# A change to a kernel

A Trainium2 kernel in raw Bass. Each change is traced through the code before it is run; then its result is given, and at the end why.

## The inputs

From the reference program:

~~~python
D_MODEL = 1024
BATCH = 1
SEQ = 512
DEPTH = 2
GRID_W = 64
CTX_LEN = 256
N_MIXERS = 4
HEAD_DIM = 64
ATTN_SCALE = HEAD_DIM ** -0.5
ROPE_THETA = 10000.0
NORM_EPS = 1e-6
Q_BLOCK = 128
N_MOD = 6
DA_HEADS = D_MODEL // (2 * HEAD_DIM)
NA_HEADS = D_MODEL // HEAD_DIM
NA_ROWS_MAX = 8
NA_COLS = 16
LRU_WIDTH = D_MODEL
LRU_BLOCK = 256
LRU_BLOCKS = LRU_WIDTH // LRU_BLOCK
LRU_CONV = 4
LRU_C = 8.0
GQA_Q_HEADS = D_MODEL // HEAD_DIM
GQA_KV_HEADS = GQA_Q_HEADS // 4
D_FF = 4 * D_MODEL
N_MIXERS_2 = 2
N_ATT_LAYERS = (DEPTH + 1) // 2
N_SSM_LAYERS = DEPTH // 2
ATT_HEADS = 16
ATT_KV_HEADS = 4
ATT_GROUP = ATT_HEADS // ATT_KV_HEADS
ATT_DIM = ATT_HEADS * HEAD_DIM
ATT_IN_DIM = ATT_DIM + 2 * ATT_KV_HEADS * HEAD_DIM
WINDOW = 128
BLOCK = 128
SPAN = BLOCK + 2 * WINDOW
ROPE_BASE = 10000.0
ROPE_AXIS_DIM = HEAD_DIM // 2
SSM_D_INNER = 2 * D_MODEL
SSM_HEAD_DIM = 64
SSM_HEADS = SSM_D_INNER // SSM_HEAD_DIM
SSM_GROUPS = 4
SSM_GROUP_HEADS = SSM_HEADS // SSM_GROUPS
def setup_inputs(seed=0):
    out = dict(first_inputs(seed))
    for name, value in second_inputs(seed + 1).items():
        if name != "x":
            out[name + "_2"] = value
    return out
def setup_inputs(seed=0):
    import zlib
    import numpy as np
    out = dict(_drawn_inputs(seed))
    spreads = {}
    factors = {'norm1_g': 8.0,
     'norm2_g': 4.361,
     'a_q_norm_g': 8.0,
     'a_k_norm_g': 8.0,
     'a_lambda_q1': 8.0,
     'a_lambda_k1': 8.0,
     'a_lambda_q2': 8.0,
     'a_lambda_k2': 8.0,
     'a_subln_g': 8.0,
     'b_q_norm_g': 8.0,
     'b_k_norm_g': 8.0,
     'b_rpb': 54.398,
     'ctx_2': 6.304,
     'c_ctx_2': 3.811,
     'b_mod_2': 3.087,
     'att_sink_2': 8.0,
     'ssm_conv_b_2': 8.0,
     'ssm_d_2': 8.0,
     'ssm_norm_g_2': 33.51}
    for name, (base, spread) in spreads.items():
        noise = np.random.default_rng([zlib.crc32(name.encode()), seed]).standard_normal(out[name].shape)
        drawn = base * np.exp(spread * noise) if base else spread * noise
        out[name] = jnp.asarray(drawn.astype(out[name].dtype))
    for name, factor in factors.items():
        out[name] = (out[name] * factor).astype(out[name].dtype)
    return out
~~~

## The kernel

This version passes the check below. Parts that the changes do not touch are left out, as marked.

~~~python
from contextlib import ExitStack, contextmanager
import numpy as np
import concourse.bass as bass
from concourse import mybir
P = 128
D = 1024
KD = D // P
LAT_TILES, CTX_TILES = 4, 2
TOK_TILES = LAT_TILES + CTX_TILES
N_LAT, N_CTX = LAT_TILES * P, CTX_TILES * P
N_TOK = N_LAT + N_CTX
GRID_W = 64
# ... lines 13 to 33 left out
AX = mybir.AxisListType
# ... lines 35 to 68 left out
def load_half(K, sp, g, h, src, first=False):
# ... lines 70 to 80 left out
def stream_loads(K, sp, stage, load_mod=None):
# ... lines 82 to 118 left out
        K.shared = block
        yield
        K.shared = None
        K.feed = None
# ... lines 123 to 145 left out
    def __init__(self, K, src, k_tiles, classes, gate, pairs=None):
# ... lines 147 to 153 left out
    def evacuated(self, K, pe, k, c=None):
# ... lines 155 to 166 left out
class Norm:
    def __init__(self, K, kind, tiles, out, rows=None, junk=None):
# ... lines 169 to 184 left out
        link = Chain(dve, K.dve_chain)
# ... lines 186 to 190 left out
    def normalise(self, K, dve):
# ... lines 192 to 199 left out
        if self.rows is not None:
# ... lines 201 to 205 left out
            ins = dve.scalar_tensor_tensor(self.out[:, t, :], self.out[:, t, :], K.rstd[:, t:t + 1], bias[:, :], ALU.mult, ALU.add)
# ... lines 207 to 227 left out
        link = Chain(act, K.act_chain)
# ... lines 229 to 250 left out
class Affine:
# ... lines 252 to 255 left out
    def step(self, K, dve, count):
        for i in range(self.i, min(self.i + count, 2 * self.n)):
# ... lines 258 to 262 left out
            else:
                dve.wait_ge(K.gained.h, self.ga0 + i - self.n + 1)
                ins = dve.tensor_tensor(K.x[:, t, :], K.x[:, t, :], self.bias[:, :], ALU.add)
# ... lines 266 to 268 left out
    feed, K.feed = K.feed, None
# ... lines 270 to 275 left out
    def __init__(self, K, stream, next_stream, chunked=False, unrolled=False):
# ... lines 277 to 296 left out
def gemm_stage(K, stream, nxt, k_tiles, tiles, evacuate, evac_on, hi_t=None, lo_t=None, hold=False, norm=None, affine=None, behind=None, turning=None,
               before_turns=False):
# ... lines 299 to 410 left out
    K.held = st.g0 + stream.count if hold else None
# ... lines 412 to 420 left out
def residual_add(K, pool, count, t, n, j):
    pool.wait_ge(K.scaled.h, count + 1)
    x = K.x[:, t, ds(n * SLAB_N, SLAB_N)]
    pool.tensor_tensor(x, x, K.scaled_buf[:, j % 2, :], ALU.add).then_inc(K.added.h, 1)
def mlp_stage(K, stream, nxt, tiles, mod=None, hold=False, norm=None):
# ... lines 426 to 440 left out
    def load_mod(sp, c, half, again=True):
# ... lines 442 to 450 left out
    def modulation_products(dve, c, half):
# ... lines 452 to 454 left out
        for k in range(half * SLAB_K, (half + 1) * SLAB_K):
            for cls in range(2):
# ... lines 457 to 459 left out
                else:
                    dve.wait_ge(K.mod_product.h, 2 * KD * c + (mp0 + 2 * (k - 1) + cls + 1))
                    ins = dve.scalar_tensor_tensor(acc, K.mod_wide[:, k, :], col, acc, ALU.mult, ALU.add)
                ins.then_inc(K.mod_product.h, 1)
    def modulation_sums(dve, c, cls):
        dve.wait_ge(K.mod_turned.h, 2 * c + (mt0 + cls + 1))
        dve.tensor_reduce(K.mod_sum[:, 0:MOD_W // P, cls:cls + 1].rearrange("p b x -> p (b x)"), mod_psum.rearrange("p (b j) -> p b j", j=P),
                          AX.X, ALU.add).then_inc(K.mod_summed.h, 1)
# ... lines 468 to 630 left out
    K.held = st.g0 + 2 * chunks if hold and not st.last else None
# ... lines 632 to 646 left out
def operand_stage(K, src, k_tiles, ctx, dst_hi, dst_lo, scale=None, bias=None, norm=None, affine=None, feat=None, gate=None, gate_scale=1.0,
# ... lines 648 to 654 left out
    held, K.held = K.held, None
# ... lines 656 to 659 left out
    def lo_parts(dve):
        for k in range(k_tiles):
# ... lines 662 to 669 left out
            if pairs is not None and k + 2 < k_tiles:
                pairs.pair(K, dve, k + 2)
# ... lines 672 to 738 left out
        K.feed = Feed(fl0, operand=operand) if late is None else LateFeed(fl0, operand, late, K.scale_done.n)
# ... lines 740 to 753 left out
def mod_sums(K, dve, psum, blocks):
    return dve.tensor_reduce(K.mod_sum[:, 0:blocks, :], psum[:, 0:blocks * P].rearrange("p (b j x) -> p b x j", j=4, x=32)[:, :, 0:2, :],
                             AX.X, ALU.add)
def mod_add(K, dve, layer, n0, count):
    b_at = (1 + layer // 2) * P + (layer % 2) * 6 * KD
    return dve.tensor_tensor(K.modT_all[:, ds(n0 + layer * 6 * KD, count), :], K.mod_sum[:, 0:count, :],
                             K.vecs[:, ds(n0 + b_at, count)].unsqueeze(2).to_broadcast([P, count, 2]), ALU.add)
class LateRows:
# ... lines 762 to 778 left out
    def sums(self, K, dve, part):
        link = Chain(dve, K.dve_chain)
# ... lines 781 to 785 left out
        link(dve.tensor_scalar(K.mod_scale[:, half, :], K.modT[:, KD + part * SLAB_K:KD + (part + 1) * SLAB_K, :], 1.0, None, ALU.add))
# ... lines 787 to 805 left out
        if j == 0:
            pe.wait_ge(K.feat_lo.h, self.lo + kk + 1)
        if kk == 0 and j in (2, 4):
            self.operand.evacuated(K, pe, j // 2)
def clear_stage(K):
    with engines(K) as block:
        @block.gpsimd
        def _(pool):
            pool.memset(K.rel_table[:, :, :], 0.0).then_inc(K.cleared.h, 1)
            pool.memset(K.eps6[:, :], NORM_EPS)
            pool.memset(K.eps5[:, :], LN_EPS)
            pool.memset(K.eps_ln[:, :], LN_EPS / ALPHA ** 2)
            pool.memset(K.one[:, :], 1.0).then_inc(K.cleared.h, 1)
            for s in K.credited:
                pool.sem_inc(s.h, CREDIT)
def start_stage(K, x, ctx, first, w_mod, groups, rpb, lambdas, norm):
    nc = K.nc
    blocks = 4
    rows = w_mod.rearrange("(k p) n -> p k n", p=P)
    ld0 = [s.n for s in K.mod_loaded]
    us0, tr0, cn0, sm0, ro0, mt0, dc0 = (s.n for s in (K.mod_used, K.turned, K.c_done, K.small_loaded, K.row_out, K.mod_turned,
                                                       K.dve_chain))
    n_vectors = sum(len(g) for g in groups)
    ac0 = K.act_chain.n
    late = LateRows(K, us0, ro0, mt0, ld0)
    def mod_block(eng, b):
        eng.dma_start(K.mod_first[b % 3][:, :, :], rows[:, :, b * SLAB_N:(b + 1) * SLAB_N]).then_inc(K.mod_loaded[b].h, 16)
    with engines(K) as block:
        @block.sync
        def _(sp):
            sp.dma_start(K.ident[:, :], K.c_ident).then_inc(K.ident_loaded.h, 16)
            for g, vectors in enumerate(groups):
                row = 0
                for v in vectors:
                    n = v.shape[0] // P
                    sp.dma_start(K.vec_in[row:row + n, g, :], v.rearrange("(k p) -> k p", p=P)).then_inc(K.small_loaded.h, 16)
                    row += n
            for i, v in enumerate(lambdas):
                sp.dma_start(K.lam_in[:, i, :], v.partition_broadcast(P)).then_inc(K.lam_loaded.h, 16)
            sp.wait_ge(K.cleared.h, 1)
            sp.dma_start(K.rel_table[:, 1:1 + REL_ROWS, REL_AT:REL_AT + REL_COLS], rpb).then_inc(K.rel_loaded.h, 16)
            sp.wait_ge(K.inputs_loaded.h, 32)
            load_half(K, sp, 0, 0, first.half(0, 0), first=True)
            mod_block(sp, 2)
            mod_block(sp, 1)
            sp.wait_ge(K.dve_chain.h, dc0 + 6)
            sp.dma_start(K.rel_dram.rearrange("(h r c) -> h r c", r=REL_ROWS + 2, c=P), K.rel_table[:, :, :]).then_inc(K.rel_loaded.h, 16)
            sp.wait_ge(K.mod_used.h, us0 + 1)
            mod_block(sp, 3)
            sp.wait_ge(K.std_done.h, norm.sd0 + norm.n)
            load_half(K, sp, 0, 1, first.half(0, 1), first=True)
            for h in range(2):
                load_half(K, sp, 1, h, first.half(1, h))
        @block.scalar
        def _(act):
            act.dma_start(K.x[:, 0:LAT_TILES, :], x.rearrange("(t p) n -> p t n", p=P)).then_inc(K.inputs_loaded.h, 16)
            act.dma_start(K.x[:, LAT_TILES:TOK_TILES, :], ctx.rearrange("(t p) n -> p t n", p=P)).then_inc(K.inputs_loaded.h, 16)
            mod_block(act, 0)
            act.preload_act_table(ACT.Exp)
            act.wait_ge(K.c_done.h, cn0 + 1)
            act.activation(K.cexp[:, :], K.vecs[:, 0:4 * KD], ACT.Exp, scale=-1.0).then_inc(K.c_done.h, 1)
            act.wait_ge(K.dve_chain.h, dc0 + 4)
            act.activation(K.lam_sum[:, :], K.lam_sum[:, :], ACT.Exp).then_inc(K.act_chain.h, 1)
            K.act_chain.n += 1
            act.wait_ge(K.inputs_loaded.h, 32)
            act.wait_ge(K.cleared.h, 2)
            norm.roots(K, act)
            late.copies(K, act, 0)
        @block.vector
        def _(dve):
            link = Chain(dve, K.dve_chain)
            dve.memset(K.psum[:, 0:4, :], 0.0)
            dve.wait_ge(K.turned.h, tr0 + 1)
            for g, vectors in enumerate(groups):
                n = sum(v.shape[0] for v in vectors) // P
                ins = dve.tensor_copy(K.vecs[:, g * P:g * P + n], K.bank[7][:, g * P:g * P + n])
            ins.then_inc(K.c_done.h, 1)
            dve.wait_ge(K.c_done.h, cn0 + 2)
            dve.memset(K.bank[7][:, 2 * P:4 * P], 0.0)
            link(dve.tensor_scalar(K.cexp[:, :], K.cexp[:, :], 1.0, None, ALU.add))
            link(dve.reciprocal(K.cexp[:, :], K.cexp[:, :]))
            for block_i in range(2):
                at = slice(block_i * 2 * KD, (block_i + 1) * 2 * KD)
# ... lines 889 to 895 left out
            link(dve.tensor_reduce(K.lam_sum[:, :], v[:, :, 0, :], AX.X, ALU.add))
# ... lines 897 to 904 left out
            dve.wait_ge(K.inputs_loaded.h, 32)
# ... lines 906 to 927 left out
    K.held = 0
# ... lines 929 to 935 left out
def gate_evacuations(K, act, mm0, classes, scale=1.0):
# ... lines 937 to 941 left out
def scale_stage(K, part, gain_at=None, bias_at=None):
    with engines(K) as block:
        @block.vector
        def _(dve):
            link = Chain(dve, K.dve_chain)
            ins = dve.tensor_scalar(K.mod_scale[:, :, :], K.modT[:, part * KD:(part + 1) * KD, :], 1.0, None, ALU.add)
            if bias_at is not None:
# ... lines 949 to 951 left out
                ins = dve.tensor_tensor(K.mod_bias[:, :, :], K.mod_bias[:, :, :], K.modT[:, (part - 1) * KD:part * KD, :], ALU.add)
# ... lines 953 to 959 left out
class PairNorm:
# ... lines 961 to 970 left out
    def pair(self, K, dve, p):
# ... lines 972 to 977 left out
    def rest(self, K, dve):
        self.pair(K, dve, 0)
        self.pair(K, dve, 1)
# ... lines 981 to 994 left out
def heads_gemm_stage(K, stream, nxt, parts, gains, rope=None):
# ... lines 996 to 1003 left out
    class Part:
        def __init__(self, n0, n1, tiles, gain):
# ... lines 1006 to 1008 left out
            self.sq, self.ss, self.rs, self.nm = K.sq_done.n, K.sums_done.n, K.rstd_done.n, K.normed.n
# ... lines 1010 to 1020 left out
    with engines(K) as block:
# ... lines 1022 to 1098 left out
        def _(dve):
            def sums(p, n, j):
# ... lines 1101 to 1103 left out
                dve.tensor_reduce(K.head_ss[:, j % 2, 0:heads], by_head(K.slab_sq[:, j % 2, :]), AX.X, ALU.add)\
# ... lines 1105 to 1114 left out
            def rotate(p, n, j):
# ... lines 1116 to 1122 left out
                dve.tensor_tensor(x, x, K.slab_swap[:, j % 2, :], ALU.add).then_inc(K.rotated.h, 1)
# ... lines 1124 to 1145 left out
        def _(pool):
            pool.wait_ge(K.small_loaded.h, sm0 + 16 * loads)
            for p in parts:
                if p.gain is None:
                    continue
                with pool.Fori(p.n0, p.n1) as n:
                    for j, t in enumerate(p.tiles):
                        i = (n - p.n0) * p.nt + j
                        pool.wait_ge(K.normed.h, i + (p.nm + 1))
# ... lines 1155 to 1164 left out
    K.held = st.g0 + stream.count
class Turning:
# ... lines 1167 to 1187 left out
    def dve_sums(self, K, dve, n):
        if n == 0:
            dve.wait_ge(K.small_loaded.h, K.small_loaded.n)
        for t in range(LAT_TILES):
# ... lines 1192 to 1197 left out
            dve.tensor_tensor(out, out, swapped, ALU.add).then_inc(K.rotated.h, 1)
# ... lines 1199 to 1204 left out
class Unit:
    def __init__(self, pair, tile, keys, masks=None, unrotated=()):
        self.pair, self.tile, self.keys, self.masks, self.unrotated = pair, tile, keys, masks or {}, unrotated
        self.nk = len(keys[0])
        self.width = self.nk * P
        self.at = (0, 12 - self.nk)
        self.shares = self.nk > 4
    def span(self, m):
        return slice(self.at[m] * P, (self.at[m] + self.nk) * P)
# ... lines 1214 to 1227 left out
    def chunks(self, heads):
        blocks = [self.at[m] + i for m in range(heads) for i in range(self.nk)]
# ... lines 1230 to 1234 left out
def mask_bias(K, pool, p):
    pool.wait_ge(K.g_loaded[p % 2].h, 64 * (p // 2 + 1))
    g = K.G[p % 2][:, :, :, :].rearrange("p h r c -> p (h r) c")
    pool.tensor_tensor(g, g, K.col_mask[:, :].unsqueeze(1).to_broadcast([P, 32, GRID_W]), ALU.add).then_inc(K.g_ready.h, 1)
def turn_stage(K, items, loads=(), rounded=(), copies=(), bias=False, context=None):
    sm0, st0, sr0, sg0 = K.small_loaded.n, K.src_turned.n, [s.n for s in K.src_read], K.staged.n
    copied = len(items) - len(copies)
    (g_held, K.held), used = (K.held, None), 2 * K.slabs
# ... lines 1243 to 1307 left out
                    split_lo(K, dve, g_held, 1)
            if rounded:
                dve.wait_ge(K.small_loaded.h, sm0 + 16 * len(loads))
            for dst, src in rounded:
                dve.tensor_copy(dst, src)
    K.small_loaded.n += 16 * len(loads)
    K.src_turned.n += len(items)
    K.staged.n += len(copies)
    K.src_read[0].n += (len(items) + 1) // 2
    K.src_read[1].n += len(items) // 2
def attention_stage(K, units, q_of, k_of, values, out, diff=False, bias=False, sink=False, mod=None, squares=False):
    nc = K.nc
    N = len(units)
    heads = 1 if diff else 2
    ahead = 3 if diff else 2
    chunks = [u.chunks(heads) for u in units]
    base = {s: s.n for s in (K.s_done, K.nm_done, K.p_done, K.inv_done, K.w_done, K.o_done, K.o_read, K.g_ready,
                             K.pt_done[0], K.pt_done[1], K.pt_read[0], K.pt_read[1], K.mod_used)}
    at = lambda s, k: base[s] + k + 1
    ml0, sq0 = K.mod_loaded[0].n, K.sq_done.n
    scores_of = [K.psum[:, 3 * b:3 * b + 3, :].rearrange("p a b -> p (a b)") for b in range(2)]
    S = lambda v: scores_of[v % 2]
    TB = [K.bank[6], K.bank[7]]
    ap0, sharing = K.apart.n, [sum(u.shares for u in units[:v]) for v in range(N + 1)]
    rows_at = {v: units[v].pair for v in range(N) if mod and units[v].tile == LAT_TILES}
    cols_at = {v: units[v].pair for v in range(N) if mod and units[v].tile == LAT_TILES + 1}
    order, counts = {}, [0, 0]
    for v in range(N):
        for c in range(len(chunks[v])):
            order[v, c] = counts[c % 2]
            counts[c % 2] += 1
        if v in rows_at or v in cols_at:
            order[v, "mod"] = counts[0]
            counts[0] += 1
    def last_turn(v, b):
        done = [order[v, c] for c in range(len(chunks[v])) if c % 2 == b]
        return done[-1] if done else None
    with nc.Block() as block:
        if bias:
            @block.sync
            def _(sp):
                for p in range(2, PAIRS):
                    sp.wait_ge(K.nm_done.h, at(K.nm_done, LAT_TILES * (p - 2) + LAT_TILES - 1))
                    load_bias(K, sp, p)
        elif mod:
            @block.sync
            def _(sp):
                for v, p in rows_at.items():
                    if p >= 1:
                        sp.wait_ge(K.pt_done[0].h, at(K.pt_done[0], order[v - len(units) // PAIRS, "mod"]))
                    sp.dma_start(K.mod_slab[:, :, :], mod.w[:, :, (mod.first + 4 * p) * P:(mod.first + 4 * p + 4) * P])\
                      .then_inc(K.mod_loaded[0].h, 16)
                    sp.wait_ge(K.rel_loaded.h, 32)
                    skew_bias(K, sp, (2 * p, 2 * p + 1))
        if bias:
            @block.gpsimd
            def _(pool):
                for p in range(2, PAIRS):
                    mask_bias(K, pool, p)
        @block.tensor
        def _(pe):
            def turn(v, c):
                b = c % 2
                if c == 0 and diff:
                    pe.wait_ge(K.w_done.h, at(K.w_done, v))
                elif c == 0:
                    pe.wait_ge(K.p_done.h, at(K.p_done, 2 * v + 1))
                pe.wait_ge(K.pt_read[b].h, at(K.pt_read[b], order[v, c] - 1))
                if b == 1:
                    pe.wait_ge(K.o_read.h, at(K.o_read, v - 2))
                for i, col in enumerate(chunks[v][c]):
                    mm = pe.transpose(TB[b][:, i * P:(i + 1) * P], K.p_mat[:, v % 3, col * P:(col + 1) * P], K.ident[:, :])
                mm.then_inc(K.pt_done[b].h, 1)
            def score(v, run, opens):
                u = units[v]
                _, m, col, kt, n = run
                rows = slice(m * HEAD_DIM, (m + 1) * HEAD_DIM)
                return pe.matmul(S(v)[:, col * P:(col + n) * P], q_of(u.pair, u.tile, kt in u.unrotated)[rows, :],
                                 k_of(u.pair, kt, n, rows), start=opens, stop=True, skip_group_check=True)
            def scores_early(v):
                u = units[v]
                pe.wait_ge(K.p_done.h, at(K.p_done, 2 * (v - 2) + 1))
                for run in u.segments()[0]:
                    mm = score(v, run, True)
                    if u.shares and run[1] == 1:
                        mm.then_inc(K.apart.h, 1)
                if not u.segments()[1]:
                    mm.then_inc(K.s_done.h, 1)
            def scores_late(v):
                u = units[v]
                opened = set(run[2] // 4 for run in u.segments()[0])
                for m in range(2):
                    for kt, mask in u.masks.items():
# ... lines 1401 to 1403 left out
                        opened.add(col // 4)
                for run in u.segments()[1]:
# ... lines 1406 to 1408 left out
                    opened.add(run[2] // 4)
                if u.segments()[1]:
                    mm.then_inc(K.s_done.h, 1)
            def weighted(v):
# ... lines 1413 to 1416 left out
                pe.wait_ge(K.o_read.h, at(K.o_read, v - 1))
                if v + 1 < N and len(chunks[v + 1]) > 1:
                    pe.wait_ge(K.pt_read[1].h, at(K.pt_read[1], order[v + 1, 1]))
                for i in range(u.nk):
                    for m in range(heads):
                        w = K.pT_mat[:, v % 2, (m * u.nk + i) * P:(m * u.nk + i + 1) * P]
                        val = values(u.pair, m, u.keys[m][i])
                        first, last = i == 0, i == u.nk - 1
# ... lines 1425 to 1428 left out
                if not diff:
                    pe.wait_ge(K.inv_done.h, at(K.inv_done, v))
                    for m in range(2):
                        mm = pe.matmul(TB[1][m * HEAD_DIM:(m + 1) * HEAD_DIM, P:2 * P],
                                       K.p_inv[:, v % 4, m:m + 1].to_broadcast([P, HEAD_DIM]), K.ident[:, :], start=True, stop=True)
                mm.then_inc(K.o_done.h, 1)
            def modulation_rows(v):
                pe.wait_ge(K.mod_loaded[0].h, ml0 + 16 * (rows_at[v] + 1))
                pe.wait_ge(K.pt_read[0].h, at(K.pt_read[0], order[v, "mod"] - 1))
                mod_rows(K, pe, TB[0], mod.layer, K.mod_slab[:, :, :]).then_inc(K.pt_done[0].h, 1)
            def modulation_columns(v):
                pe.wait_ge(K.pt_read[0].h, at(K.pt_read[0], order[v, "mod"] - 1))
                mod_turns(K, pe, TB[0], K.mod_row[:, :], 4).then_inc(K.pt_done[0].h, 1)
            for s in range(-ahead, N):
                if s >= 0:
                    turn(s, 0)
                if s + ahead < N:
                    scores_early(s + ahead)
                if s >= 0 and len(chunks[s]) > 1:
                    turn(s, 1)
                if s + ahead < N:
                    scores_late(s + ahead)
                if s >= 0 and len(chunks[s]) > 2:
                    turn(s, 2)
                if s in rows_at:
                    modulation_rows(s)
                if s in cols_at:
                    modulation_columns(s)
                if s >= 1:
                    weighted(s - 1)
            weighted(N - 1)
        def turned(eng, v, c):
            b = c % 2
            eng.wait_ge(K.pt_done[b].h, at(K.pt_done[b], order[v, c]))
            eng.wait_ge(K.o_done.h, at(K.o_done, v - 2))
            n = len(chunks[v][c]) * P
            return K.pT_mat[:, v % 2, c * 4 * P:c * 4 * P + n], TB[b][:, 0:n]
        @block.scalar
        def _(act):
            def copied(v, c):
                dst, src = turned(act, v, c)
                act.activation(dst, src, ACT.Copy).then_inc(K.pt_read[c % 2].h, 1)
            def probabilities(v):
                u = units[v]
                act.wait_ge(K.nm_done.h, at(K.nm_done, v))
                if v >= 3:
                    for b in range(2):
                        if last_turn(v - 3, b) is not None:
                            act.wait_ge(K.pt_done[b].h, at(K.pt_done[b], last_turn(v - 3, b)))
                if sink:
                    act.activation(K.sink_exp[:, v % 4, :], K.sink_exp[:, v % 4, :], ACT.Exp)
                for m in range(2):
                    act.activation(K.p_mat[:, v % 3, u.span(m)], S(v)[:, u.span(m)], ACT.Exp, bias=K.neg_max[:, v % 4, m:m + 1],
                                   scale=-1.0, accum_out=K.p_sum[:, v % 4, m:m + 1]).then_inc(K.p_done.h, 1)
            def squared(v):
                u = units[v]
                act.wait_ge(K.o_read.h, at(K.o_read, v))
                act.wait_ge(K.sq_done.h, sq0 + v)
                act.activation(K.square_a[:, :], out(u.pair, u.tile), ACT.Square, accum_out=K.pair_ss[:, u.pair, u.tile:u.tile + 1])\
                   .then_inc(K.sq_done.h, 1)
            act.preload_act_table_set(EXP)
            for s in range(1 - ahead, N):
                if s >= 0:
                    copied(s, 0)
                    if diff and len(chunks[s]) > 1:
                        copied(s, 1)
                if s + ahead - 1 < N:
                    probabilities(s + ahead - 1)
                if s >= 0 and len(chunks[s]) > 2:
                    copied(s, 2)
                if squares and s >= 2:
                    squared(s - 2)
                if s in rows_at:
                    act.wait_ge(K.pt_done[0].h, at(K.pt_done[0], order[s, "mod"]))
                    act.activation(K.mod_row[:, :], TB[0], ACT.Copy).then_inc(K.pt_read[0].h, 1)
            if squares:
                act.preload_act_table(ACT.Sqrt)
                for v in range(N - 2, N):
                    squared(v)
        @block.vector
        def _(dve):
            link = Chain(dve, K.dve_chain)
            def minima(v):
                u = units[v]
                dve.wait_ge(K.s_done.h, at(K.s_done, v))
                nm = K.neg_max[:, v % 4, :]
                s = S(v)
                if bias:
                    if u.tile == 0:
                        dve.wait_ge(K.g_ready.h, at(K.g_ready, u.pair))
                    row = N_ROWS - 1 - 2 * u.tile
                    for m in range(2):
                        x = s[:, 0:4 * P] if m == 0 else s[:, 8 * P:12 * P]
                        g = K.G[u.pair % 2][:, m, row:row + N_ROWS, :].rearrange("p r c -> p (r c)")
                        dve.tensor_tensor_reduce(x, x, g, 1.0, 3e38, ALU.add, ALU.min, nm[:, m:m + 1])
                    link(dve.tensor_reduce(K.ctx_min[:, v % 4, :], s[:, 4 * P:8 * P].rearrange("p (m c) -> p m c", m=2), AX.X, ALU.min))
                    dve.tensor_tensor(nm, nm, K.ctx_min[:, v % 4, :], ALU.min).then_inc(K.nm_done.h, 1)
                    return
                if u.nk == 6:
                    ins = dve.tensor_reduce(nm, s.rearrange("p (m c) -> p m c", m=2), AX.X, ALU.min)
                else:
                    for m in range(2):
                        ins = dve.tensor_reduce(nm[:, m:m + 1], s[:, u.span(m)], AX.X, ALU.min)
                if sink:
                    link(ins)
                    pair = slice(2 * u.pair, 2 * u.pair + 2)
                    link(dve.tensor_tensor(nm, nm, K.sink_neg[:, pair], ALU.min))
                    ins = dve.tensor_tensor(K.sink_exp[:, v % 4, :], nm, K.sink_b[:, pair], ALU.add)
                ins.then_inc(K.nm_done.h, 1)
            def inverse_sums(v):
                dve.wait_ge(K.p_done.h, at(K.p_done, 2 * v + 1))
                if sink:
                    link(dve.tensor_tensor(K.p_sum[:, v % 4, :], K.p_sum[:, v % 4, :], K.sink_exp[:, v % 4, :], ALU.add))
                if diff:
                    dve.wait_ge(K.o_read.h, at(K.o_read, v - 4))
                dve.reciprocal(K.p_inv[:, v % 4, :], K.p_sum[:, v % 4, :]).then_inc(K.inv_done.h, 1)
                if diff:
                    dve.wait_ge(K.inv_done.h, at(K.inv_done, v))
                    link(dve.tensor_scalar(K.p_inv[:, v % 4, 1:2], K.p_sum[:, v % 4, 0:1], K.p_inv[:, v % 4, 1:2], K.neg_lam[:, 0:1],
                                           ALU.mult, ALU.mult))
            def combine(v):
                u = units[v]
                w = K.p_mat[:, v % 3, u.span(0)]
                dve.scalar_tensor_tensor(w, K.p_mat[:, v % 3, u.span(1)], K.p_inv[:, v % 4, 1:2], w, ALU.mult, ALU.add)\
                   .then_inc(K.w_done.h, 1)
            def finish(v):
                u = units[v]
                dve.wait_ge(K.o_done.h, at(K.o_done, v))
                if diff:
                    ins = dve.tensor_scalar(out(u.pair, u.tile), TB[1][:, 0:P], K.p_inv[:, v % 4, 0:1], None, ALU.mult)
                else:
                    link(dve.tensor_copy(K.inv_rows[:, :], TB[1][:, P:2 * P]))
                    ins = dve.tensor_tensor(out(u.pair, u.tile), TB[1][:, 0:P], K.inv_rows[:, :], ALU.mult)
                ins.then_inc(K.o_read.h, 1)
            if sink:
                link(dve.tensor_scalar(K.sink_neg[:, :], K.sink_b[:, :], -1.0, None, ALU.mult))
            for s in range(-ahead, N):
                if diff and 0 <= s + 1 < N:
                    combine(s + 1)
                if not diff and s >= 0 and len(chunks[s]) > 1:
                    dst, src = turned(dve, s, 1)
                    dve.tensor_copy(dst, src).then_inc(K.pt_read[1].h, 1)
                if s + ahead < N:
                    minima(s + ahead)
                if 0 <= s + ahead - 1 < N:
                    inverse_sums(s + ahead - 1)
                if s in cols_at:
                    dve.wait_ge(K.pt_done[0].h, at(K.pt_done[0], order[s, "mod"]))
                    mod_sums(K, dve, TB[0], 4).then_inc(K.pt_read[0].h, 1)
                    dve.wait_ge(K.pt_read[0].h, at(K.pt_read[0], order[s, "mod"]))
                    mod_add(K, dve, mod.layer, mod.first + 4 * cols_at[s], 4)
                if s >= 1:
                    finish(s - 1)
            finish(N - 1)
            K.dve_chain.n += link.k
    for s in (K.s_done, K.nm_done, K.inv_done, K.o_done, K.o_read):
        s.n += N
    K.p_done.n += 2 * N
    K.apart.n += sharing[N]
    for b in range(2):
        K.pt_done[b].n += counts[b]
        K.pt_read[b].n += counts[b]
    if diff:
        K.w_done.n += N
    if bias:
        K.g_ready.n += PAIRS
    if squares:
        K.sq_done.n += N
    K.mod_loaded[0].n += 16 * len(rows_at)
def split_stage(K, src, tiles, gate, gate_scale=1.0):
    fh0, fl0, mm0 = K.feat_hi.n, K.feat_lo.n, K.mm_done.n
    classes = 2 if tiles > LAT_TILES else 1
    part = lambda ap, t: ap[:, :, t * P:(t + 1) * P]
    source = lambda t: src[:, t, 0:D].rearrange("p (k c) -> p k c", c=P)
    with engines(K) as block:
        @block.scalar
        def _(act):
            for t in range(tiles):
                act.activation(part(K.hT_hi, t), source(t), ACT.Copy).then_inc(K.feat_hi.h, 1)
            gate_evacuations(K, act, mm0, classes, gate_scale)
        @block.vector
        def _(dve):
            for t in range(tiles):
                dve.wait_ge(K.feat_hi.h, fh0 + t + 1)
                dve.tensor_tensor(part(K.hT_lo, t), source(t), part(K.hT_hi, t).bitcast(F32), ALU.subtract)\
                   .then_inc(K.feat_lo.h, 1)
        @block.tensor
        def _(pe):
            for cls in range(classes):
                gate_rows(K, pe, gate, cls)
    K.feat_hi.n += tiles
    K.feat_lo.n += tiles
    K.mm_done.n += classes
    K.gate_done.n += 2 * classes
    K.feed = Feed(fl0, (K.gate_done.h, K.gate_done.n))
def store_stage(K, norm, out):
    with engines(K) as block:
        @block.scalar
        def _(act):
            norm.roots(K, act)
# ... lines 1629 to 1664 left out
class Steps:
# ... lines 1666 to 1704 left out
        act.activation(e, e, ACT.Exp, scale=-1.0).then_inc(K.act_chain.h, 1)
# ... lines 1706 to 1716 left out
    def dve_sums(self, K, dve):
        v, e, H2 = K.dt[:, :, :], K.a[:, :, :], self.H2
        dve.wait_ge(K.cb_done.h, self.mm0 + 2)
        dve.tensor_tensor(v, K.bank[6][:, 0:TOK_TILES * H2].rearrange("p (t h) -> p t h", h=H2),
                          K.dt_bias[:, :].unsqueeze(1).to_broadcast([P, TOK_TILES, H2]), ALU.add).then_inc(K.sums_done.h, 1)
        dve.wait_ge(K.sums_done.h, self.dv0 + 3)
        dve.scalar_tensor_tensor(e, v, -1.0, v, ALU.mult, ALU.max).then_inc(K.sums_done.h, 1)
    def dve_steps(self, K, dve):
        v, e = K.dt[:, :, :], K.a[:, :, :]
        dve.wait_ge(K.act_chain.h, self.ac0 + 4)
        dve.scalar_tensor_tensor(v.rearrange("p t h -> p (t h)"), v.rearrange("p t h -> p (t h)"), 0.0,
                                 e.rearrange("p t h -> p (t h)"), ALU.max, ALU.add).then_inc(K.sums_done.h, 1)
# ... lines 1729 to 1731 left out
def conv_stage(K, stream, nxt):
# ... lines 1733 to 1747 left out
    with engines(K) as block:
# ... lines 1749 to 1795 left out
        def _(dve):
            def body(n, back, steps=None, out=OUT):
                split_lo(K, dve, st.g0 + n + 1, 0)
                for fb in range(FB):
# ... lines 1800 to 1804 left out
                    for j in range(TAPS):
                        x = K.xt[:, fb, j:j + out]
                        tap = K.conv_cols[:, ds(n * FB + (fb + 24 * j), 1)]
                        if j == 0:
                            ins = dve.tensor_scalar(c, x, tap, K.vec_cols[:, ds(n * FB + fb, 1)], ALU.mult, ALU.add)
                        else:
                            ins = dve.scalar_tensor_tensor(c, x, tap, c, ALU.mult, ALU.add)
# ... lines 1812 to 1901 left out
SLOTS = 2 * LAT_TILES
# ... lines 1903 to 1930 left out
def scan_stage(K):
    nc = K.nc
    GH, G, H32 = GROUP_HEADS, SSM_GROUPS, SSM_HEADS
    N = G * SLOTS
# ... lines 1935 to 1946 left out
    at = lambda d, t, g: d * TOK_TILES * H32 + t * H32 + g * GH
# ... lines 1948 to 1959 left out
    with nc.Block() as block:
# ... lines 1961 to 1970 left out
        def _(pool):
# ... lines 1972 to 1977 left out
            def whole(p):
# ... lines 1979 to 1981 left out
                pool.tensor_tensor(y_of(t, g), y_of(t, g), yd(p), ALU.add).then_inc(K.y_whole.h, 1)
# ... lines 1983 to 1988 left out
            for s in range(N):
# ... lines 1990 to 2006 left out
                pool.tensor_tensor(y_of(t, g), y_of(t, g), K.y_tmp[s % 2][:, :], ALU.add).then_inc(K.y_added.h, 1)
# ... lines 2008 to 2011 left out
        def _(pe):
# ... lines 2013 to 2077 left out
            for s in range(N):
# ... lines 2079 to 2087 left out
                if s + 2 < N:
# ... lines 2089 to 2103 left out
        def _(act):
# ... lines 2105 to 2139 left out
            for s in range(N):
                g, j = s // SLOTS, s % SLOTS
                if s + 2 < N:
                    decays(s + 2)
                elif s + 2 == N:
# ... lines 2145 to 2173 left out
        def _(dve):
# ... lines 2175 to 2189 left out
            def update(k):
# ... lines 2191 to 2200 left out
                dve.tensor_tensor(state, state, K.bank[6][:, :], ALU.add).then_inc(K.state_done.h, 1)
# ... lines 2202 to 2225 left out
            for d in range(2):
                dve.scalar_tensor_tensor(K.cs_neg[:, :].rearrange("p (d t h) -> p d t h", d=2, h=H32)[:, d], lat_sums[:, d], -1.0,
                                         K.ln_dt[:, :, d * H32:(d + 1) * H32], ALU.mult, ALU.add)
# ... lines 2229 to 2249 left out
            for s in range(N):
# ... lines 2251 to 2261 left out
                if s + 1 < N:
# ... lines 2263 to 2269 left out
                if s + 2 == N:
# ... lines 2271 to 2285 left out
    for s, count in ((K.scan_staged, 1), (K.cs_done, 2), (K.cs_read, 1), (K.decay_done, 1), (K.dts_done, 1),
                     (K.turned, 2 * G), (K.b_read, 2 * G), (K.cb_done, G), (K.cb_read, G), (K.bd_done, G), (K.bc_done, N), (K.l_done, N),
                     (K.m_done, N), (K.yd_done, N), (K.yd_read, N // 2), (K.yo_done, N), (K.y_read, N), (K.y_added, N), (K.xd_done, N // 2),
                     (K.st_done, len(updates)), (K.state_done, len(updates)), (K.xdts_done, len(updates)), (K.ln_done, 2), (K.y_whole, N // 2),
                     (K.y_done, N // 2), (K.ss_done, N // 2), (K.std_done, 2), (K.rstd_done, 2)):
# ... lines 2291 to 2306 left out
def program(nc, A, out):
    K = Kernel()
    K.nc = nc
    K.shared = K.feed = K.held = None
    with ExitStack() as ctx:
# ... lines 2312 to 2332 left out
        X = region(tile_bytes)
        K.x = place("x", [P, TOK_TILES, D], X)
        c = Cursor(H)
        K.hT_hi = c.put("hT_hi", [P, KD, N_TOK], F32R)
        K.hT_lo = c.put("hT_lo", [P, KD, N_TOK], F32R)
        K.raw = [keep(f"raw{h}", [P, SLAB_K, SLAB_N]) for h in range(2)]
        K.w_hi = [keep(f"w_hi{h}", [P, SLAB_K, SLAB_N], F32R) for h in range(2)]
        K.w_lo = [keep(f"w_lo{h}", [P, SLAB_K, SLAB_N], F32R) for h in range(2)]
        K.ident = keep("ident", [P, P])
        K.modT_all = keep("modT_all", [P, 4 * 6 * KD, 2])
        K.vecs = keep("vecs", [P, 3 * P])
        K.cT = keep("cT", [P, 2, KD, 2])
        K.eps6 = keep("eps6", [P, 1])
        K.eps5 = keep("eps5", [P, 1])
        K.one = keep("one", [P, 1])
        K.eps_ln = keep("eps_ln", [P, 1])
        K.ssum = keep("ssum", [P, 8])
        K.lnms = keep("lnms", [P, 8])
        K.rstd = keep("rstd", [P, 8])
        K.mod_scale = keep("mod_scale", [P, KD, 2])
        K.mod_bias = place("mod_bias", [P, KD, 2], kept.at)
        K.pair_ss = place("pair_ss", [P, PAIRS, TOK_TILES], kept.at)
        K.head_ss = keep("head_ss", [P, 2, 32])
        K.pair_std = place("pair_std", [P, PAIRS, TOK_TILES], kept.at)
        K.head_ln = keep("head_ln", [P, 2, 32])
        K.head_rstd = keep("head_rstd", [P, 2, 32])
        K.neg_max = keep("neg_max", [P, 4, 2])
        K.p_sum = keep("p_sum", [P, 4, 2])
        K.p_inv = keep("p_inv", [P, 4, 2])
        K.sink_exp = keep("sink_exp", [P, 4, 2])
        K.ctx_min = keep("ctx_min", [P, 4, 2])
        K.mod_sum = keep("mod_sum", [P, 6, 2])
        K.lam_sum = keep("lam_sum", [P, 2])
        K.neg_lam = keep("neg_lam", [P, 1])
        K.sub_gain = keep("sub_gain", [P, 1])
        K.ln_stats = keep("ln_stats", [P, TOK_TILES, 2, 6])
        K.ln_mv = keep("ln_mv", [P, TOK_TILES, 2])
        qkv_end = R + TOK_TILES * 3 * D * 4
        c = Cursor(R, R + R_BYTES)
        K.mod_first = [c.put(f"mod_first{b}", [P, KD, SLAB_N]) for b in range(3)]
        c = Cursor(qkv_end, R + R_BYTES)
        K.vec_in = c.put("vec_in", [P, 3, P])
        K.cexp = c.put("cexp", [P, 4 * KD])
        K.first_rows = [c.put("first_rows0", [P, 2, SLAB_N]), place("first_rows1", [P, 2, SLAB_N], qkv_end + 4 * 2 * N_TOK)]
        assert c.at <= qkv_end + 4 * 2 * N_TOK
        K.xhat = place("xhat", [P, TOK_TILES, D], R + 4 * 2 * SLAB_N)
        K.xhat_far = place("xhat_far", [P, TOK_TILES, D], R + 48 * 1024)
        K.out_gain = place("out_gain", [P, D], qkv_end)
        K.out_bias = place("out_bias", [P, D], qkv_end + 4 * D)
        K.ff_gain = place("ff_gain", [P, D], R + 4 * 1024)
        K.ff_bias = place("ff_bias", [P, D], R + 8 * 1024)
        K.mix_gain = place("mix_gain", [P, D], R + 28 * 1024)
        K.mix_bias = place("mix_bias", [P, D], R + 36 * 1024)
        K.feat = place("feat", [P, 2, N_TOK], qkv_end)
        c = Cursor(R, R + R_BYTES)
        K.scaled_buf = c.put("scaled_buf", [P, 2, SLAB_N])
        K.uT_hi = c.put("uT_hi", [P, SLAB_K, N_TOK], F32R)
        K.uT_lo = c.put("uT_lo", [P, SLAB_K, N_TOK], F32R)
        K.relu_mlp = c.put("relu_mlp", [P, 2, SLAB_N])
        K.sq = c.put("sq", [P, 2, SLAB_N])
# ... lines 2393 to 2395 left out
        K.gate = c.put("gate", [P, 2, D])
        K.mod_wide = c.put("mod_wide", [P, KD, 6 * P])
        K.mod_row_wide = place("mod_row_wide", [P, 6 * P], c.at)
        K.mod_acc = c.put("mod_acc", [P, 2, 6 * P])
        K.lam_in = place("lam_in", [P, 4, HEAD_DIM], H + 40 * 1024)
        K.qkv = place("qkv", [P, TOK_TILES, 3 * D], R)
        c = Cursor(qkv_end, R + R_BYTES)
        K.head_gain = c.put("head_gain", [P, 2, HEAD_DIM])
        K.rope_cos = c.put("rope_cos", [P, LAT_TILES, HEAD_DIM])
        K.rope_sin = c.put("rope_sin", [P, LAT_TILES, HEAD_DIM])
        tables_at = c.at
        K.sink_b = c.put("sink_b", [P, 16])
        K.sink_neg = c.put("sink_neg", [P, 16])
        K.col_mask = c.put("col_mask", [P, GRID_W])
        K.near_mask = c.put("near_mask", [P, 2, P])
        c = Cursor(H)
        K.head_sq = c.put("head_sq", [P, 2, 2 * D])
        K.head_swap = c.put("head_swap", [P, 2, 2 * D])
        c = Cursor(H)
        K.p_mat = c.put("p_mat", [P, 3, 2 * N_TOK])
# ... lines 2416 to 2459 left out
        c = Cursor(X)
# ... lines 2461 to 2468 left out
        assert c.at <= X + tile_bytes
        K.z_buf = place("z_buf", [P, LAT_TILES, SLAB_N], X)
        c = Cursor(X)
# ... lines 2472 to 2516 left out
        K.inputs_loaded = sem("inputs_loaded", 0)
# ... lines 2518 to 2562 left out
        K.s_done = sem("s_done")
        K.nm_done = sem("nm_done")
        K.p_done = sem("p_done")
        K.w_done = sem("w_done")
        K.apart = sem("apart")
        K.inv_done = sem("inv_done")
        K.pt_done = [sem(f"pt_done{b}") for b in range(2)]
        K.o_done = sem("o_done")
        K.o_read = sem("o_read")
# ... lines 2572 to 2667 left out
        q_of = lambda pair, t, unrotated: K.qkv[:, t, pair * P:(pair + 1) * P]
        k_of = lambda pair, kt, n, rows: K.qkv[rows, kt:kt + n, D + pair * P:D + (pair + 1) * P]
        mixed = [0, 4, 1, 5, 2, 3]
        attention_stage(K, [Unit(p, t, (every if t < LAT_TILES else [4, 5],) * 2) for p in range(PAIRS) for t in mixed], q_of, k_of,
                        lambda pair, m, kt: K.qkv[:, kt, 2 * D + pair * P:2 * D + (pair + 1) * P],
                        lambda pair, t: K.qkv[:, t, pair * P:(pair + 1) * P], diff=True,
# ... lines 2674 to 2690 left out
        attention_stage(K, [Unit(p, t, (latent + [4, 5], [4, 5] + latent)) for p in range(PAIRS) for t in latent], q_of, k_of,
                        lambda pair, m, kt: K.qkv[:, kt, 2 * D + (2 * pair + m) * HEAD_DIM:2 * D + (2 * pair + m + 1) * HEAD_DIM],
                        lambda pair, t: K.qkv[:, t, pair * P:(pair + 1) * P], bias=True)
        with together(K):
# ... lines 2695 to 2707 left out
            turn_stage(K, [turned_in_place(K.qkv2, t, h * 4 * P, -SCALE) for t in every for h in range(2)]
                       + [turned_in_place(K.roped, t, h * 4 * P, -SCALE) for t in latent for h in range(2)]
                       + [doubled_keys(t) for t in every], copies=[doubling(t) for t in every],
                       loads=[(K.sink_b[:, :], A["att_sink_2"][0].partition_broadcast(P)), (K.near_mask[:, :, :], A["const_near_mask"])],
# ... lines 2712 to 2718 left out
        attention_stage(K, units, lambda pair, t, unrotated: (K.qkv2 if unrotated else K.roped)[:, t, pair * P:(pair + 1) * P],
                        lambda pair, kt, n, rows: K.kT[rows, pair // 2, kt * P:(kt + n) * P],
                        lambda pair, m, kt: K.qkv2[:, kt, D + (KV_HEADS + pair // 2) * HEAD_DIM:D + (KV_HEADS + pair // 2 + 1) * HEAD_DIM],
                        lambda pair, t: K.qkv2[:, t, pair * P:(pair + 1) * P], sink=True)
# ... lines 2723 to 2812 left out
~~~

## The check

Each version is built for the chip and then run in the instruction-level simulator with its race detector on. The run must end, and the outputs must be finite and agree with the reference within bounds. A version can fail by a data race, a semaphore race, a deadlock, NaN or inf, wrong values, a read of memory that it has not written, or a refusal by the build. The simulator fills memory that was never written with NaN and refuses most reads of bytes that still belong to an earlier tile.

## Change 1, to the kernel above

~~~diff
--- before.py
+++ after.py
@@ -1347,7 +1347,7 @@
             @block.sync
             def _(sp):
                 for p in range(2, PAIRS):
-                    sp.wait_ge(K.nm_done.h, at(K.nm_done, LAT_TILES * (p - 2) + LAT_TILES - 1))
+                    sp.wait_ge(K.nm_done.h, at(K.nm_done, 2 * (LAT_TILES * (p - 2) + LAT_TILES - 1) + 1))
                     load_bias(K, sp, p)
         elif mod:
             @block.sync
@@ -1470,7 +1470,8 @@
                 act.activation(dst, src, ACT.Copy).then_inc(K.pt_read[c % 2].h, 1)
             def probabilities(v):
                 u = units[v]
-                act.wait_ge(K.nm_done.h, at(K.nm_done, v))
+                if sink:
+                    act.wait_ge(K.nm_done.h, at(K.nm_done, 2 * v + 1))
                 if v >= 3:
                     for b in range(2):
                         if last_turn(v - 3, b) is not None:
@@ -1478,6 +1479,7 @@
                 if sink:
                     act.activation(K.sink_exp[:, v % 4, :], K.sink_exp[:, v % 4, :], ACT.Exp)
                 for m in range(2):
+                    act.wait_ge(K.nm_done.h, at(K.nm_done, 2 * v + m))
                     act.activation(K.p_mat[:, v % 3, u.span(m)], S(v)[:, u.span(m)], ACT.Exp, bias=K.neg_max[:, v % 4, m:m + 1],
                                    scale=-1.0, accum_out=K.p_sum[:, v % 4, m:m + 1]).then_inc(K.p_done.h, 1)
             def squared(v):
@@ -1517,24 +1519,22 @@
                     if u.tile == 0:
                         dve.wait_ge(K.g_ready.h, at(K.g_ready, u.pair))
                     row = N_ROWS - 1 - 2 * u.tile
+                    dve.tensor_reduce(K.ctx_min[:, v % 4, :], s[:, 4 * P:8 * P].rearrange("p (m c) -> p m c", m=2), AX.X, ALU.min)
                     for m in range(2):
                         x = s[:, 0:4 * P] if m == 0 else s[:, 8 * P:12 * P]
                         g = K.G[u.pair % 2][:, m, row:row + N_ROWS, :].rearrange("p r c -> p (r c)")
-                        dve.tensor_tensor_reduce(x, x, g, 1.0, 3e38, ALU.add, ALU.min, nm[:, m:m + 1])
-                    link(dve.tensor_reduce(K.ctx_min[:, v % 4, :], s[:, 4 * P:8 * P].rearrange("p (m c) -> p m c", m=2), AX.X, ALU.min))
-                    dve.tensor_tensor(nm, nm, K.ctx_min[:, v % 4, :], ALU.min).then_inc(K.nm_done.h, 1)
+                        link(dve.tensor_tensor_reduce(x, x, g, 1.0, 3e38, ALU.add, ALU.min, nm[:, m:m + 1]))
+                        dve.tensor_tensor(nm[:, m:m + 1], nm[:, m:m + 1], K.ctx_min[:, v % 4, m:m + 1], ALU.min).then_inc(K.nm_done.h, 1)
                     return
-                if u.nk == 6:
-                    ins = dve.tensor_reduce(nm, s.rearrange("p (m c) -> p m c", m=2), AX.X, ALU.min)
-                else:
-                    for m in range(2):
-                        ins = dve.tensor_reduce(nm[:, m:m + 1], s[:, u.span(m)], AX.X, ALU.min)
+                for m in range(2):
+                    ins = dve.tensor_reduce(nm[:, m:m + 1], s[:, u.span(m)], AX.X, ALU.min)
+                    if not sink:
+                        ins.then_inc(K.nm_done.h, 1)
                 if sink:
                     link(ins)
                     pair = slice(2 * u.pair, 2 * u.pair + 2)
                     link(dve.tensor_tensor(nm, nm, K.sink_neg[:, pair], ALU.min))
-                    ins = dve.tensor_tensor(K.sink_exp[:, v % 4, :], nm, K.sink_b[:, pair], ALU.add)
-                ins.then_inc(K.nm_done.h, 1)
+                    dve.tensor_tensor(K.sink_exp[:, v % 4, :], nm, K.sink_b[:, pair], ALU.add).then_inc(K.nm_done.h, 2)
             def inverse_sums(v):
                 dve.wait_ge(K.p_done.h, at(K.p_done, 2 * v + 1))
                 if sink:
@@ -1581,9 +1581,10 @@
                     finish(s - 1)
             finish(N - 1)
             K.dve_chain.n += link.k
-    for s in (K.s_done, K.nm_done, K.inv_done, K.o_done, K.o_read):
+    for s in (K.s_done, K.inv_done, K.o_done, K.o_read):
         s.n += N
-    K.p_done.n += 2 * N
+    for s in (K.p_done, K.nm_done):
+        s.n += 2 * N
     K.apart.n += sharing[N]
     for b in range(2):
         K.pt_done[b].n += counts[b]
~~~

### Trace

**Step 1. Hunks, in diff order.**
- Hunk 1: the bias stage's sync queue waits for a doubled `nm_done` count before `load_bias`.
- Hunk 2: `probabilities` waits for `nm_done` at `2 * v + 1` only under `sink`.
- Hunk 3: each Exp waits for `at(K.nm_done, 2 * v + m)`. It reads PSUM `S(v)[:, u.span(m)]` and `neg_max[:, v % 4, m]`, and writes `p_mat` and `p_sum`.
- Hunk 4, bias: the `ctx_min` reduction goes first. Each half then has a linked `tensor_tensor_reduce` and a one-column minimum that increments `nm_done`.
- Hunk 4, others: the single `nk == 6` reduction is gone. Two reductions remain, each incrementing when there is no sink. The sink path increments once by 2.
- Hunk 5: `nm_done.n` advances by `2 * N`.

**Step 2. Do the new counts agree?** `at(s, k)` is base + k + 1.
- Without sink, unit 0 raises the count to base+1 and base+2. Its Exps wait for `at(0)` = base+1 and `at(1)` = base+2.
- Unit 20 waits for base+41 and base+42. The last diff unit, v = 47 (8 pairs of 6 tiles), waits for base+95 and base+96, and the stage adds 96.
- With sink, unit v goes from base+2v to base+2v+2 in one increment. The first wait asks for base+2v+2, and the two in the loop are already met.

All the stage's increments come from the Vector engine, in order, so no other increment can meet a wait. The counts agree.

**Step 3. Is the bias load's wait equal to the old one?** For p = 2, `2 * (0 + 3) + 1` = 7 gives base+8, which is four units of two. For p = 7, `2 * (20 + 3) + 1` = 47 gives base+48, which is units 0 to 23, or pairs 0 to 5. `G[p % 2]` is overwritten only after the last `tensor_tensor_reduce` of pair p−2. That operation precedes the minimum that raises the count. The load remains ordered.

**Step 4. Bias data on the Vector queue.** Does the one-column minimum see its operands? `link(dve.tensor_tensor_reduce(...))` puts the chain between the producer of `nm[:, m:m+1]` and its reader. The `ctx_min` reduction has no link of its own, but it lies before the linked instruction. The Trainium skill's TensorE page calls the Vector queue strict FIFO, and its VectorE page says that one intervening Vector operation removes the stale same-engine read. The linked operation is such an intervening operation, and the chain's wait for its increment covers the earlier reduction in that queue too. `K.dve_chain.n += link.k` includes the second link per unit. The operands are SBUF columns on the same partitions, and each `tensor_tensor_reduce` has one PSUM input, as before.

**Step 5. Bias banks, since Exp 0 can now run beside the Vector work for half 1.** `S(v)` is three banks of four 128-column blocks each. With `nk` = 6, `at = (0, 6)`.
- Exp 0 reads blocks 0 to 5, which are banks 0 and 1 of the triple.
- The work for half 1 reads and writes `s[:, 8 * P:12 * P]`, blocks 8 to 11, bank 2 only.
- Bank 1 is read by `ctx_min`, which now comes first and has finished by the first `nm_done` increment.

No shared bank is active on both engines here. The moved reduction closes this.

**Step 6. Diff banks.** Does the same separation hold? The stage runs `mixed = [0, 4, 1, 5, 2, 3]`. Tiles 0 to 3 use `every`; their `nk` is 6, because the context tiles' `[4, 5]` is the only shorter list and `mixed` ranges over six tiles. The spans are:
- `span(0)` = `slice(0, 768)`: banks 0 and 1.
- `span(1)` = `slice(768, 1536)`: banks 1 and 2.

Columns 512 to 1023 are one bank, so both halves lie in it, on all 128 partitions.

Unit v = 0 occupies banks 0 to 2 of PSUM. The Vector engine executes:
1. `tensor_reduce(nm[:, 0:1], s[:, 0:768])`, with `nm_done` going to base+1.
2. `tensor_reduce(nm[:, 1:2], s[:, 768:1536])`, with `nm_done` going to base+2.

The Scalar engine, released at base+1, executes Exp 0 on `S(0)[:, 0:768]`. Nothing makes the second reduction wait for that Exp, and nothing makes that Exp wait for the second reduction. Both may therefore read bank 1 at once: blocks 4 and 5 by Scalar, blocks 6 and 7 by Vector.

**Step 7. Does another wait order them?** For v < 3 the `pt_done` waits are skipped, and for later units they concern `p_mat` of v−3. The former `act.wait_ge(K.nm_done.h, at(K.nm_done, v))` came after the single whole reduction and ordered both halves. Under diff, `sink` is false, so its replacement is skipped as well. `apart` is raised by TensorE on score matmuls. Its waits are left out, but none is printed in `minima` or `probabilities`, both of which are shown whole.

In time, Exp 0 reaches columns 512 to 767 after its first 512 elements, while the reduction starts on 768 to 1023 at once. The two may miss each other in that bank on one schedule, but no edge guarantees it. Unit v = 1 is a context tile with `nk` = 2: blocks 0 to 1 and 10 to 11, in separate banks. Unit 2 uses `S(0)` again with `nk` = 6, and v = 46 and 47 (tiles 2 and 3) repeat the overlap.

**Step 8. Is read against read a fault?** The bytes are disjoint and neither side writes, so a byte-level detector would see nothing. The Trainium skill's PSUM page says that Scalar and Vector on one bank and quadrant collide even when both read, even at disjoint columns, and that colliding readers mostly get wrong data. This is a PSUM bank conflict by that rule. Whether the simulator's detector counts read pairs is not shown.

**Step 9. Remaining hazards.**
- Score reuse: `scores_early(v)` waits for both Exps of v−2, and Exp 1 follows the second reduction, so TensorE cannot overwrite what is still being read.
- `neg_max` slot v % 4 was last read by the Exps of v−4, which are complete before `s_done(v)`. Its two columns are distinct bytes.
- `inverse_sums` still waits for `at(K.p_done, 2 * v + 1)`.
- In sink, `sink_exp` is read only after the full count. `link(ins)` covers the second reduction, and the first precedes it in the queue.
- `.then_inc(K.nm_done.h, 2)` on a compute operation: the overview page of the Trainium skill lists compute increments as 1. A refusal is conceivable, but nothing printed shows such a check.
- No wait depends on a later increment, so no cycle appears.

**Step 10. Weighing.** Counts, chain links and buffer reuse hold. The first and strongest fault is the unordered Scalar and Vector access to the middle bank of `S(v)` in the diff stage, from unit 0. The increment of 2 is a smaller risk. The forecast is a PSUM bank conflict, with the main doubt being whether two reads are reported.

Verdict before the run: it fails with a data race (chance of passing: 36 in 100).

### Result

The version failed with a data race.

~~~text
PsumBankConflict: PSUM bank conflict (core 0): Activation READ(psum) and the earlier DVE READ(psum) both use PSUM bank 1, partitions 0-31, and nothing orders them: the earlier instruction is DVE instruction #187 and engine Activation is only synchronized with DVE instructions through #186.
Prior Instruction I-4650 : DVE TensorReduce out=[dt.float32@neg_max_76_set+1:[[8, 128], [1, 1]]] in=[dt.float32@psum_set+768:[[4096, 128], [1, 768]]] op=AluOpType.min axis=AxisListType.X  update:S[nm_done]++1
Current Instruction I-3979 : ACT Activation wait:S[nm_done]>=9 out=[dt.float32@p_mat_123_set:[[4608, 128], [1, 768]], dt.float32@p_sum_77_set:[[8, 128], [1, 1]]] in=[dt.float32@psum_set:[[4096, 128], [1, 768]], dt.float32@neg_max_76_set:[[8, 128], [1, 1]], -1, 0] func=ActivationFunctionType.Exp  update:S[p_done]++1
~~~

## Trying a fix

Step 6 found this: the earlier reader, DVE #187, is the second reduction (`psum_set+768`); Exp 0, waiting for `nm_done>=9`, covers only #186. A repair must make Exp 0 await both increments where halves share bank 1; bias, which reads that bank first, needs no such wait.

~~~diff
--- before.py
+++ after.py
@@ -1471,5 +1471,5 @@
             def probabilities(v):
                 u = units[v]
-                if sink:
+                if sink or (u.shares and not bias):
                     act.wait_ge(K.nm_done.h, at(K.nm_done, 2 * v + 1))
                 if v >= 3:
~~~

Exp 0 of a six-block diff unit now follows the second reduction, so no Vector read of bank 1 is left beside it. Two-block context units and the bias units keep the early start, on separate banks. No count changes, and the Vector queue reaches both increments without waiting for that Exp, so no cycle arises. The remaining doubts lie in later stages that the failure hid: the bias minima and the sink increment of 2. Chance of passing: 85 in 100.

The patched version passed the check.

The pass confirms that holding Exp 0 of a six-block diff unit until both `nm_done` increments orders the shared bank. The patch cures the fault; it gives up that Exp's overlap with the second reduction, while context and bias units keep theirs. Whether reading the shared bank first, as the bias path does, would have kept it was not tried, so the added wait is one way to order the bank and not, as the "must" above has it, the only one. The increment of 2 ran only with the rest, and the patched version was not run on a chip.

## Why change 1 failed

The deciding rule comes from the message and from the PSUM page of the Trainium skill: Scalar and Vector accesses to one bank and quadrant at the same time collide, reads against reads and disjoint columns included. Before the change, `act.wait_ge(K.nm_done.h, at(K.nm_done, v))` followed an increment raised after all of the unit's reductions. That page measures an error status and mostly wrong data, so a chip run would be harmed whenever the two streams overlap in that bank.

The trace in hindsight. The forecast was right. Step 6 decided it, and step 7 found no other edge. The result settles step 8's doubt, "Whether the simulator's detector counts read pairs is not shown": it does. Step 9's doubt about the increment by 2 is answered for this check, since the patched version keeps that increment and passes.

Step 6 took `nk` 6 from the left-out `every`; the message's 768-wide accesses bear it out. Step 4 relied on the left-out body of `Chain`; the patched version keeps the bias lines of step 4 and passes.

To carry over. When one completion signal over a multi-bank PSUM region is split into per-part signals, map each part to its 512-value fp32 banks. A part boundary inside a bank can leave two engines' accesses unordered there, and if they meet there at the same time in one 32-partition quadrant they collide, even when both only read disjoint columns.
